# A change to a kernel

A Trainium2 kernel in raw Bass. Each change is traced through the code before it is run; then its result is given, and at the end why.

## The inputs

From the reference program:

~~~python
D_MODEL = 1024
BATCH = 1
SEQ = 512
DEPTH = 2
GROUP_WIDTH = 256
MIX_WIDTH = 4 * GROUP_WIDTH
Q_BLOCK = 128
EPS = 1e-6
D_FF = 2816
A_HEADS = 4
A_HEAD_DIM = 64
IDX_HEADS = 8
IDX_DIM = 32
TOPK_MAX = 256
REL_BUCKETS = 32
REL_MAX_DIST = 128
B_HEADS = 4
B_KEY_DIM = 32
B_VAL_DIM = 64
B_GATE_RANK = 16
B_GATE_TAU = 16.0
B_CHUNK = 64
C_CHANNELS = 256
C_KERNEL = 31
D_HEADS = 4
D_Q_RANK = 256
D_KV_RANK = 128
D_NOPE = 64
D_ROPE = 32
D_V = 64
D_QK = D_NOPE + D_ROPE
ROPE_THETA = 10000.0
IN_WIDTHS = (
    A_HEADS * A_HEAD_DIM, A_HEADS * A_HEAD_DIM, A_HEADS * A_HEAD_DIM,
    IDX_HEADS * IDX_DIM, IDX_DIM, IDX_HEADS,
    B_HEADS * B_KEY_DIM, B_HEADS * B_KEY_DIM, B_HEADS * B_VAL_DIM,
    B_GATE_RANK, B_HEADS * B_VAL_DIM,
    2 * C_CHANNELS,
    D_Q_RANK, D_KV_RANK, D_ROPE,
)
IN_WIDTH = sum(IN_WIDTHS)
N_EVEN = (DEPTH + 1) // 2
N_ODD = DEPTH // 2
HEAD_DIM = 64
ATT_HEADS = D_MODEL // (2 * HEAD_DIM)
ATT_WIDTH = ATT_HEADS * HEAD_DIM
ATT_BLOCK = 128
def setup_inputs(seed=0):
    out = dict(first_inputs(seed))
    for name, value in second_inputs(seed + 1).items():
        if name != "x":
            out[name + "_2"] = value
    return out
def setup_inputs(seed=0):
    import zlib
    import numpy as np
    out = dict(_drawn_inputs(seed))
    spreads = {}
    factors = {'a_q_norm': 6.361,
     'a_k_norm': 6.045,
     'd_qa_norm': 6.422,
     'd_kva_norm': 2.993,
     'd_q_norm': 6.984,
     'd_k_norm': 7.126,
     's5_a_re_2': 200.0,
     'rg_conv_b_2': 4.158,
     'rg_b_r_2': 64.0,
     'rg_b_i_2': 42.476,
     's5_a_im_2': 56.68,
     's5_log_dt_2': 60.368,
     's5_b_re_2': 64.0,
     's5_b_im_2': 64.0,
     's5_c_re_2': 64.0,
     's5_c_im_2': 64.0}
    for name, (base, spread) in spreads.items():
        noise = np.random.default_rng([zlib.crc32(name.encode()), seed]).standard_normal(out[name].shape)
        drawn = base * np.exp(spread * noise) if base else spread * noise
        out[name] = __import__('jax').numpy.asarray(drawn.astype(out[name].dtype))
    for name, factor in factors.items():
        out[name] = (out[name] * factor).astype(out[name].dtype)
    return out
~~~

## The kernel

This version passes the check below. Parts that the changes do not touch are left out, as marked.

~~~python
import math
from itertools import count
import numpy as np
import concourse.bass as bass
from concourse import mybir
from contextlib import ExitStack
F32 = mybir.dt.float32
F32R = mybir.dt.float32r
I32 = mybir.dt.int32
ALU = mybir.AluOpType
ACT = mybir.ActivationFunctionType
AX = mybir.AxisListType
P = 128
SEQ = 512
TB = SEQ // P
D = 1024
KD = D // P
FF = 2816
NF = FF // P
DEPTH = 2
# ... lines 21 to 23 left out
TOPK = min(256, SEQ // 4)
A_HEADS, A_DIM = 4, 64
IDX_HEADS, IDX_DIM = 8, 32
B_HEADS, B_KEY, B_VAL, B_CHUNK, B_RANK = 4, 32, 64, 64, 16
NCH = SEQ // B_CHUNK
# ... lines 29 to 31 left out
E_HEADS, E_DIM, E_ROPE = 8, 64, 16
# ... lines 33 to 35 left out
S5_Q = 4
GQ = SSM_G // S5_Q
LRU_TAPS = 4
# ... lines 39 to 125 left out
ROWS2 = [("rg_conv_b_2", 8), ("rg_b_r_2", 8), ("rg_b_i_2", 8), ("rg_lam_2", 8),
         ("rg_conv_w_2", 8 * LRU_TAPS)]
# ... lines 128 to 134 left out
RL, NRL = row_starts(LAYER_ROWS)
R2, NR2 = row_starts([("layers", DEPTH * NRL)] + ROWS2)
NR3 = DEPTH * TAPS * 2
Z_LABELS = ["cg0", "ca0", "cg1", "ca1", "br0", "br1", "iq0", "iq1", "ik", "misc", "aq0", "aq1", "ak0", "ak1", "dcq0", "dcq1",
            "dckv", "bq", "bk"]
# ... lines 140 to 145 left out
IDX_UNITS = [(tb, h) for tb in (3, 2, 1) for h in range(IDX_HEADS)]
Z_IDX = [0] * 10 + [3] * 6 + [2] * 3
# ... lines 148 to 154 stand in the diff
assert len(Z_TAPS) == len(Z_ROUNDS) == NZU and sum(Z_TAPS) == 2 * TAPS
Z_SEQ = []
_left = list(IDX_UNITS)
# ... lines 158 to 188 left out
class Stage:
# ... lines 190 to 192 left out
    def after(self):
        n = len(self.loads)
        return (self.units + n, self.splits + 1, self.results + self.result, self.ffns + self.is_ffn,
                [self.slots[q] + sum(l for m, l in enumerate(self.loads) if self.slot(m) == q) for q in range(SLOTS)])
    def slot(self, n):
        return (self.units + n) % SLOTS
    def loaded(self, n):
        q = self.slot(n)
        return 16 * (self.slots[q] + sum(l for m, l in enumerate(self.loads[:n + 1]) if self.slot(m) == q))
    def last_in(self, slots):
        return self.units + max(n for n in range(len(self.loads)) if self.slot(n) in slots) + 1
STAGES, _before = {}, (0, 0, 0, 0, [0] * SLOTS)
for _n in [(_k, _l) for _l in range(DEPTH) for _k in ("ffn1", "in", "out", "ffn2")] + [
        ("out", "even"), ("ffn", "even"), ("in", "odd"), ("out", "odd"), ("ffn", "odd")]:
    _ffn = _n[0].startswith("ffn")
    _loads = Z_LOADS if _n[0] == "in" and _n[1] != "odd" else [1] * (UNITS if _ffn else 2 * KD if _n[0] == "in" else KD)
    STAGES[_n] = Stage(_before, _loads, _n[0] != "in", _ffn)
# ... lines 210 to 217 left out
def pairs_to(t, j):
    return sum(4 if u in LATE_TURNS else 3 for u in range(t)) + j
def last_pairs_to(t):
    return sum(u not in LATE_TURNS for u in range(t)) + 1
# ... lines 222 to 224 left out
MEAN_M = DOWN_BANKS.index(MEAN_BANK)
FIN_BANKS = (0, 2, 5, 4)
# ... lines 227 to 233 stand in the diff
class Sem:
    def __init__(self, h, per, start):
        self.h, self.per, self.start = h, per, start
    def by(self, layer, k):
        return self.start + layer * self.per + k
# ... lines 239 to 241 left out
def program(nc, I, out):
    ctx = ExitStack()
    with ctx:
# ... lines 245 to 261 left out
        col2 = sb("col2", [P, NR2])
# ... lines 263 to 271 left out
        arena = sb("arena", [P, 46, SEQ])
# ... lines 273 to 285 left out
        pb = [ctx.enter_context(nc.psum_tensor(f"bank{i}", [P, SEQ], F32)) for i in range(8)]
        bias_dram = nc.dram_tensor("bias_by_distance", [A_HEADS, BIAS_N], F32, kind="Internal")
        def C(name):
            a, w = CONST_COLS[name]
            if a >= CONST_W - PRO_W:
                a -= CONST_W - PRO_W
                return arena[:, 12:14, :].rearrange("p t c -> p (t c)")[:, a:a + w]
            return cst[:, a:a + w]
        def T(n):
            return arena[:, n, :]
# ... lines 296 to 311 left out
        t_ab, t_qe, t_kdt, t_um = 23, 44, 42, 9
        t_o, t_osq, t_or = [10, 20], [39, 41], [2, 36]
# ... lines 314 to 321 left out
        def Sst(c):
            return scratch[:, (c - 1) // 2, ((c - 1) % 2) * 256:((c - 1) % 2) * 256 + 256]
# ... lines 324 to 329 left out
        b_values = arena[:, t_bv:t_bv + 2, :].rearrange("p t c -> p (t c)").rearrange("p (b c) -> p b c", b=TB)
# ... lines 331 to 336 left out
        e_q, e_k, e_v, e_u, e_cos, e_sin = 0, 4, 8, 12, 16, 17
# ... lines 338 to 352 left out
        rope_t = [T(32), T(33)]
# ... lines 354 to 361 left out
        spc = sb("spc", [P, 8, KD])
# ... lines 363 to 367 left out
        xpad = arena[:, 0:9, :].rearrange("p t c -> p (t c)")[:, 0:KD * (LRU_TAPS - 1 + SEQ)].rearrange(
# ... lines 369 to 411 left out
        top_max = sem("top_max", 3 * TOPK // 8)
        top_rep = sem("top_rep", 3 * TOPK // 8)
# ... lines 414 to 424 left out
        y_conv = sem("y_conv", 2)
# ... lines 426 to 434 left out
        u_msk = sem("u_msk", NCH - 1)
        s_ready = sem("s_ready", NCH - 1)
        at_ps = sem("at_ps", TB)
        at_sb = sem("at_sb", 2 * TB)
        o_ps = sem("o_ps", 2)
        o_sq = sem("o_sq", 2)
        on_ps = sem("on_ps", 2)
        on_ln = sem("on_ln", 2)
        on_r = sem("on_r", 2)
        o_n = sem("o_n", 2)
        y_b = sem("y_b", 2)
# ... lines 446 to 473 left out
        par = sem("par")
        par_act = sem("par_act")
        cd_ps = sem("cd_ps")
        cd_sb = sem("cd_sb")
        x_pow = sem("x_pow", 12)
# ... lines 479 to 499 left out
        rot_ps = sem("rot_ps")
        rot_s = sem("rot_s")
        rot_c = sem("rot_c")
        rot_ready = sem("rot_ready")
# ... lines 504 to 508 left out
        pad_zero = sem("pad_zero")
# ... lines 510 to 513 left out
        sp_step = sem("sp_step")
# ... lines 515 to 801 left out
        def pe_z(pe, st):
            ni = 0
            for n, t in enumerate(Z_SEQ):
# ... lines 805 to 843 left out
                else:
                    pe.e.wait_ge(mn_ln.h, mn_ln.by(pe.l, 6))
                    for q in range(Z_TOK):
# ... lines 847 to 850 left out
                        for r in range(2):
                            k = 2 * q + r
                            for tb in range(TB):
                                cols = slice(tb * P, (tb + 1) * P)
# ... lines 855 to 871 left out
                nc.tensor.matmul(bank, C("blk64"), T(t_zsq[i]), start=True, stop=True).then_inc(mn_ps.h, 1)
# ... lines 873 to 906 left out
        def pe_mixers(pe):
# ... lines 908 to 910 left out
            for i in range(8 + 1):
# ... lines 912 to 930 left out
                if i == 1:
# ... lines 932 to 935 left out
                    for tb in range(TB):
# ... lines 937 to 950 left out
                if i == 6:
                    pe.e.wait_ge(dr_s.h, dr_s.by(pe.l, 5))
                    pe.e.wait_ge(conv_sq.h, conv_sq.by(pe.l, 2))
# ... lines 954 to 978 stand in the diff
                if i < U:
                    ops["ready"](pe, i)
# ... lines 981 to 1012 left out
                if u >= 0 and u % 8 == 7:
# ... lines 1014 to 1017 left out
                    for tb in range(TB):
# ... lines 1019 to 1030 left out
            return T(t_bm[BM.index(u) % 3])[:, 0:(tb + 1) * P], 0
        def hyb_v(m, h, b):
            t = t_dv if m == "D" else t_av
# ... lines 1034 to 1045 stand in the diff
                eng.e.wait_ge(dh_ready.h, dh_ready.by(eng.l, h + 1))
                eng.e.wait_ge(dn_x.h, dn_x.by(eng.l, 5 + h))
            if m == "A" and h == 0 and tb == 0:
                eng.e.wait_ge(mn_x.h, mn_x.by(eng.l, 4))
                eng.e.wait_ge(pro_sb.h, 4 + 2 + A_HEADS)
            if u in BM:
                eng.e.wait_ge(att_bm.h, att_bm.by(eng.l, BM.index(u) + 1))
# ... lines 1053 to 1058 left out
        E_UNITS = [("E", h, tb) for h in range(E_HEADS) for tb in range(TB)]
        e_vv = arena[:, e_v:e_v + 4, :]
        def even_qk(m, h):
            r = 64 * (h % 2)
            return T(e_q + h // 2)[r:r + 64, :], T(e_k + h // 2)[r:r + 64, :]
        def even_ready(eng, u):
            if u == 0:
                eng.e.wait_ge(glu_sb.h, 4)
            m, h, tb = E_UNITS[u]
            if tb == 0 and h % 2 == 0:
                eng.e.wait_ge(rot_ready.h, 2 * (h // 2) + 2)
            if u == 0:
                eng.e.wait_ge(ez_sb.h, len(E_Z))
        EVEN = dict(qk=even_qk, mask=lambda m, h, tb, u: (C("lnmult")[:, SEQ - (tb + 1) * P:], 0),
                    v=lambda m, h, b: e_vv[:, b, h * E_DIM:(h + 1) * E_DIM], ready=even_ready)
        def pe_even(pe, norms):
            inc = [0, 0]
            nz = 0
            for t in E_SEQ:
# ... lines 1078 to 1123 left out
                elif t[0] == "v":
# ... lines 1125 to 1130 left out
                    for g in range(GQ):
                        cols = slice(g * S5_N, (g + 1) * S5_N)
# ... lines 1133 to 1217 left out
        def _(e):
# ... lines 1219 to 1260 left out
            pe_out(pe, STAGES["out", "even"], Y_EVEN, att_free)
# ... lines 1262 to 1265 left out
            pe_out(pe, STAGES["out", "odd"], Y_ODD, lambda pe, m: None)
            pe_mean(pe, post_turn(2), 2)
            pe_ffn(pe, STAGES["ffn", "odd"], n + 3)
            pe_mean(pe, post_turn(3), 3)
            for n in range(2 * TB):
                q, tb = n // TB, n % TB
# ... lines 1272 to 1278 left out
        def act_squares(act, n):
            nc.scalar.preload_act_table_set(LN_EXP)
            for k in range(KD):
                act.e.wait_ge(x_ready.h, n * KD + (k + 1))
                nc.scalar.activation(T(SQ + k), x[:, k, :], ACT.Square).then_inc(sq_done.h, 1)
        def act_norm(act, n, st=None):
            act_squares(act, n)
            act.e.wait_ge(norm_ps.h, turn(n) + 1)
            nc.scalar.activation(T(RT), pb[MEAN_BANK][:, :], ACT.Ln, bias=C("eps")).then_inc(norm_ln.h, 1)
# ... lines 1288 to 1295 stand in the diff
            if n == 0:
                act_units(act, st, 0, 2)
            else:
                for j, k in enumerate(order):
# ... lines 1300 to 1302 left out
                    nc.scalar.activation(xn_hi[:, k, :], x[:, k, :], ACT.Identity, scale=g(k)).then_inc(xn_hi_ready.h, 1)
                    nc.scalar.activation(T(SQ + j), x[:, k, :], ACT.Square).then_inc(sq_done.h, 1)
# ... lines 1305 to 1309 left out
            nc.scalar.activation(gain_r, gain_r, ACT.Exp, scale=-0.5).then_inc(norm_r.h, 1)
            if n == 0:
                for k in range(KD):
                    nc.scalar.activation(xn_hi[:, k, :], x[:, k, :], ACT.Identity, scale=g(k)).then_inc(xn_hi_ready.h, 1)
                for h in range(A_HEADS):
                    act.e.wait_ge(pro_ps.h, KD + 4 + 2 + h + 1)
                    nc.scalar.activation(bias[:, h, :], pb[4 + h][:, :], ACT.Copy).then_inc(pro_sb.h, 1)
                act_units(act, st, 2, 4)
            nc.scalar.preload_act_table(ACT.Silu if st.is_ffn else ACT.Gelu_apprx_tanh)
        def chunk_hi(st, k):
            return (z_hi if st in Z_STAGES else xn_hi)[:, k, :]
        def split_unit(slot):
            nc.scalar.activation(w_hi[:, slot, :, :].rearrange("p k c -> p (k c)"), wunit[:, slot, :], ACT.Copy).then_inc(u_hi.h, 1)
# ... lines 1323 to 1346 left out
        def rstd(act, src, dst, ln, r, k):
            nc.scalar.activation(dst, src, ACT.Ln, bias=C("eps")[0:dst.shape[0], :]).then_inc(ln.h, 1)
            act.e.wait_ge(ln.h, ln.by(act.l, k))
            nc.scalar.activation(dst, dst, ACT.Exp, scale=-0.5).then_inc(r.h, 1)
# ... lines 1351 to 1362 left out
        def act_z(act, st):
# ... lines 1364 to 1367 left out
            for n, t in enumerate(Z_SEQ):
# ... lines 1369 to 1377 left out
                elif t[0] == "iw":
                    act.e.wait_ge(z_ps.h, z_ps.by(act.l, 1))
                    nc.scalar.activation(wA, bank[:, 0:32], ACT.Copy,
                                         scale=float((IDX_DIM * IDX_HEADS) ** -0.5)).then_inc(z_sb.h, 1)
                elif t[0] == "z":
# ... lines 1383 to 1392 left out
                    else:
                        f = {"br": ACT.Silu, "cg": ACT.Sigmoid}.get(label[:2], ACT.Copy)
                        scale = float(B_KEY ** -0.5) if label == "bq" else 1.0
# ... lines 1396 to 1427 left out
        def act_mixers(act):
            for i in range(8 + 1):
                if i < 8:
# ... lines 1431 to 1434 left out
                    if i in (4, 5):
                        nc.scalar.activation(T(t_hsq[i % 2])[64:96, :], T(t_kpe)[64:96, :], ACT.Square)
                    nc.scalar.activation(T(t_hsq[i % 2])[0:w, :], pb[i % 2][0:w, :], ACT.Square).then_inc(dh_sq.h, 1)
                    nc.scalar.activation(T(t_hraw[i % 2])[0:w, :], pb[i % 2][0:w, :], ACT.Copy).then_inc(dh_sq.h, 1)
                if i >= 1:
# ... lines 1440 to 1445 left out
                    rstd(act, pb[2][0:D_QK, :], T(t_hr[u % 2])[0:D_QK, :], dn_ln, dn_r, u + 1)
                if i == 1:
                    act.e.wait_ge(kt_ps.h, kt_ps.by(act.l, 1))
                    nc.scalar.activation(T(t_kdt), pb[7][:, :], ACT.Copy).then_inc(kt_sb.h, 1)
                if i == 2:
                    for q in range(2):
                        act.e.wait_ge(dv_ps.h, dv_ps.by(act.l, q + 1))
                        act.e.wait_ge(g_exp.h, g_exp.by(act.l, 4))
                        nc.scalar.activation(T(t_dv + q), pb[4 + q][:, :], ACT.Copy).then_inc(dv_sb.h, 1)
                if i == 4:
                    for ct in range(2):
                        act.e.wait_ge(conv.h, conv.by(act.l, TAPS * (ct + 1)))
                        nc.scalar.activation(T(t_csq[ct]), T(t_hc[ct]), ACT.Square).then_inc(conv_sq.h, 1)
                if i == 7:
                    act.e.wait_ge(mn_ps.h, mn_ps.by(act.l, 7))
                    rstd(act, pb[3][:, :], T(t_cr), mn_ln, mn_r, 7)
            act.e.wait_ge(mn_x.h, mn_x.by(act.l, 11))
            for ct in range(2):
                nc.scalar.activation(y[:, 4 + ct, :], T(t_hc[ct]), ACT.Silu).then_inc(y_conv.h, 1)
# ... lines 1465 to 1476 stand in the diff
                if first:
                    first(act, i)
                if i < U:
# ... lines 1480 to 1484 left out
                    nc.scalar.activation(p_buf(units, i)[:, 0:N], pb[(0, 1, 4)[i % 3]][:, 0:N], ACT.Exp,
                                         bias=nmax[:, c:c + 1], accum_out=psum_[:, c:c + 1]).then_inc(att_exp.h, 1)
                u = i - 4
                if 0 <= u < U:
# ... lines 1489 to 1495 left out
                    nc.scalar.activation(o_buf(units, p)[:, a:a + 64], pb[6 + u % 2][:, a:a + 64], ACT.Identity,
                                         scale=rsum[:, u % 4:u % 4 + 1]).then_inc(att_on.h, 1)
                u = i - 6
                if u >= 0 and u % 8 == 7:
                    act.e.wait_ge(att_y.h, att_y.by(act.l, u // 8 + 1))
                    o = pb[5][:, :]
                    nc.scalar.activation(xn_hi[:, ytile(u // 8), :], o, ACT.Copy).then_inc(xn_hi_ready.h, 1)
                    nc.scalar.activation(y[:, ytile(u // 8), :], o, ACT.Copy).then_inc(y_att.h, 1)
                if 6 <= i < 10:
                    mixed(act, i - 6)
                    k = order[i - 6]
                    nc.scalar.activation(xn_hi[:, k, :], y[:, k, :], ACT.Copy).then_inc(xn_hi_ready.h, 1)
# ... lines 1508 to 1512 left out
        def act_units(act, st, a, b):
            for n in range(a, b):
                act.e.wait_ge(u_in[st.slot(n)].h, st.loaded(n))
# ... lines 1516 to 1530 stand in the diff
            act.e.wait_ge(par.h, 3)
            nc.scalar.activation(pow_e, pow_e, ACT.Exp).then_inc(par_act.h, 1)
            act.e.wait_ge(par.h, 9)
            nc.scalar.activation(c_sin, c_fr, ACT.Sin, scale=TWO_PI).then_inc(par_act.h, 1)
            nc.scalar.activation(c_cos, c_f2, ACT.Sin, scale=TWO_PI).then_inc(par_act.h, 1)
            act.e.wait_ge(par.h, 15)
            nc.scalar.activation(pow_s, pow_s, ACT.Sin, scale=TWO_PI).then_inc(par_act.h, 1)
            nc.scalar.activation(pow_c, pow_c, ACT.Sin, scale=TWO_PI).then_inc(par_act.h, 1)
# ... lines 1539 to 1541 left out
            for t in E_SEQ:
                if t[0] == "z":
# ... lines 1544 to 1552 left out
                    if n == "v":
                        act.e.wait_ge(q_pow.h, 3 * S5_Q)
                        nc.scalar.activation(e_vv[:, 2 * c:2 * c + 2, (b % 2) * 256:(b % 2 + 1) * 256],
                                             bank[:, :].rearrange("p (q c) -> p q c", q=2), ACT.Copy).then_inc(ez_sb.h, 1)
                    else:
                        dst = T(dict(u=e_u, q=e_q, k=e_k)[n] + i)
# ... lines 1559 to 1562 left out
                        nc.scalar.activation(dst, src, ACT.Copy,
                                             scale=float(E_DIM ** -0.5) if n == "q" else 1.0).then_inc(ez_sb.h, 1)
# ... lines 1565 to 1603 left out
        def act_post(act, m, st):
            nc.scalar.preload_act_table_set(LN_EXP)
            for k in range(KD):
# ... lines 1607 to 1610 left out
                nc.scalar.activation(T(SQ + k), down_bank(k), ACT.Square).then_inc(sq_done.h, 1)
# ... lines 1612 to 1614 left out
            nc.scalar.activation(T(RT2), T(RT2), ACT.Exp, scale=-0.5).then_inc(norm_r.h, 1)
        def act_gates(act, b):
            for g in range(2):
                for m in (2 * b, 2 * b + 1):
                    act.e.wait_ge(og_ps.h, 4 * b + 2 * g + m % 2 + 1)
                    bcol = R2["rg_b_i_2" if g else "rg_b_r_2"] + m
                    nc.scalar.activation(T((o_i if g else o_r) + m), pb[4 + 2 * g + m % 2][:, :], ACT.Sigmoid,
                                         bias=col2[:, bcol:bcol + 1]).then_inc(og_sb.h, 1)
        def act_decay(act, half):
            act.e.wait_ge(og_sb.h, 2 * KD // 2 * (half + 1))
            act.e.wait_ge(sp_step.h, SP_STEPS)
            ks = range(LRU_HALF * half, LRU_HALF * (half + 1))
            for k in ks:
                if half:
                    act.e.wait_ge(o_b.h, k - LRU_HALF + 1)
                nc.scalar.activation(o_fac[k % LRU_HALF], T(o_r + k), ACT.Tanh, scale=spc[:, 7, k:k + 1]).then_inc(o_th.h, 1)
            for k in ks:
                act.e.wait_ge(o_th.h, k + 1)
                nc.scalar.activation(T(o_r + k), T(o_r + k), ACT.Exp, scale=spc[:, 7, k:k + 1]).then_inc(o_a.h, 1)
        def act_sqrt(act, half):
            for k in range(LRU_HALF * half, LRU_HALF * (half + 1)):
# ... lines 1636 to 1643 stand in the diff
                act_units(act, st, n + 4, min(n + 5, 2 * KD))
                if n in GATES_AT:
# ... lines 1646 to 1654 left out
            for k in range(KD):
# ... lines 1656 to 1658 left out
                nc.scalar.activation(xn_hi[:, k, :], T(o_xc + k), ACT.Copy).then_inc(xn_hi_ready.h, 1)
                act_units(act, then, k + 2, min(k + 3, SLOTS))
            act_units(act, then, SLOTS, KD)
            act_units(act, STAGES["ffn", "odd"], 0, 2)
# ... lines 1663 to 1801 left out
        def dve_units(dve, st, a, b):
            for n in range(a, b):
                dve.e.wait_ge(u_hi.h, st.units + n + 1)
                split_rest(st.slot(n))
# ... lines 1806 to 1827 left out
        TOP_N = TOPK // 8
        def dve_top(dve, first, end):
            for nt in range(first, min(end, 3 * TOP_N)):
                tb, r = 3 - nt // TOP_N, nt % TOP_N
                if r:
                    dve.e.wait_ge(top_rep.h, top_rep.by(dve.l, nt))
                else:
                    dve.e.wait_ge(idx_mask.h, idx_mask.by(dve.l, 4 - tb))
                nc.vector.max(m8, score(tb)).then_inc(top_max.h, 1)
                dve.e.wait_ge(top_max.h, top_max.by(dve.l, nt + 1))
                nc.vector.match_replace(score(tb), m8, score(tb), SENTINEL).then_inc(top_rep.h, 1)
                if r == TOP_N - 1:
                    dve.e.wait_ge(top_rep.h, top_rep.by(dve.l, nt + 1))
                    nc.vector.tensor_scalar(score(tb), score(tb), 0.9 * SENTINEL, NEG, ALU.is_gt, ALU.mult).then_inc(top_done.h, 1)
# ... lines 1842 to 1856 left out
        def dve_z_gate(dve):
# ... lines 1858 to 1868 left out
            mid = b[:, :, B_CHUNK // 2 - 1:B_CHUNK // 2].to_broadcast([P, NCH, B_CHUNK])
            end = b[:, :, B_CHUNK - 1:B_CHUNK].to_broadcast([P, NCH, B_CHUNK])
# ... lines 1871 to 1886 left out
        def dve_z(dve, st):
            ni = nc_ = nt = 0
            for n in range(2, NZU):
                dve_units(dve, st, n, n + 1)
# ... lines 1891 to 1896 left out
                    dve_z_gate(dve)
                dve_z_norm(dve, Z_NORMED.get(n, ()))
# ... lines 1899 to 1905 stand in the diff
            nc.vector.tensor_tensor(um, pb[6 + c % 2][:, 0:256], C("headblk"), ALU.mult).then_inc(u_msk.h, 1)
            dve.e.wait_ge(u_msk.h, u_msk.by(dve.l, c + 1))
            if c == 0:
                dve.e.sem_inc(s_ready.h, 1)
            else:
                dve.e.wait_ge(s_ready.h, s_ready.by(dve.l, c))
                nc.vector.scalar_tensor_tensor(out=Sst(c + 1), in0=Sst(c), scalar=glast[:, c:c + 1], in1=um,
                                               op0=ALU.mult, op1=ALU.add).then_inc(s_ready.h, 1)
        def dve_inside(dve, tb):
            dve.e.wait_ge(at_ps.h, at_ps.by(dve.l, tb + 1))
            for q in range(2):
# ... lines 1917 to 1919 left out
                nc.vector.tensor_tensor(att_diag[r, tb, :, r], src, tri, ALU.mult).then_inc(at_sb.h, 1)
        def dve_mixers(dve):
            for n, (e_, t) in enumerate(((T(t_qe), t_bq), (W(w_e1), t_bq), (W(w_e2), t_bk))):
# ... lines 1923 to 1930 left out
            for i in range(8 + 1):
# ... lines 1932 to 1960 left out
                if 1 <= i < NCH:
# ... lines 1962 to 1964 left out
                if i == 7:
                    dve.e.wait_ge(mn_r.h, mn_r.by(dve.l, 7))
                    for ct in range(2):
# ... lines 1968 to 1979 stand in the diff
                                               in1=T(t_or[pr]), op0=ALU.mult, op1=ALU.mult).then_inc(o_n.h, 1)
        def dve_attention(dve, units, st, order, then, first=None):
            U = len(units)
            for i in range(U + 2):
# ... lines 1984 to 2007 left out
                if 15 <= i < 15 + SLOTS:
                    dve_units(dve, st, i - 15, i - 14)
# ... lines 2010 to 2041 left out
        def dve_even(dve):
            V = nc.vector
            ts, tt, stt = V.tensor_scalar, V.tensor_tensor, V.scalar_tensor_tensor
# ... lines 2045 to 2047 left out
                return c.unsqueeze(1).to_broadcast([P, 2 * S5_L, SSM_G])
            def wide(c):
                return c.unsqueeze(2).to_broadcast([P, SSM_G, SSM_C])
# ... lines 2051 to 2056 stand in the diff
            done(2)
            tt(pw, powers, steps(c_ard), ALU.mult).then_inc(par.h, 1)
            ts(c_t1, c_th, float(1 / (2 * math.pi)), None, ALU.mult).then_inc(par.h, 1)
            done(4)
            ts(c_n, c_t1, MAGIC, None, ALU.add).then_inc(par.h, 1)
            done(5)
            ts(c_n, c_n, MAGIC, None, ALU.subtract).then_inc(par.h, 1)
# ... lines 2064 to 2066 left out
            ts(c_t2, c_fr, 0.25, None, ALU.is_gt).then_inc(par.h, 1)
            done(8)
            stt(c_f2, c_fr, 0.25, c_t2, ALU.add, ALU.subtract).then_inc(par.h, 1)
            tt(pa, powers, steps(c_fr), ALU.mult).then_inc(par.h, 1)
            done(10)
            ts(pow_c, pow_a, MAGIC, None, ALU.add).then_inc(par.h, 1)
            done(11)
            ts(pow_c, pow_c, MAGIC, None, ALU.subtract).then_inc(par.h, 1)
            done(12)
            tt(pow_s, pow_a, pow_c, ALU.subtract).then_inc(par.h, 1)
            done(13)
# ... lines 2078 to 2084 stand in the diff
            tt(c_nim, c_r, c_sin, ALU.mult).then_inc(par.h, 1)
            tt(c_den, c_are, c_are, ALU.mult).then_inc(par.h, 1)
            tt(c_t1, c_aim, c_aim, ALU.mult).then_inc(par.h, 1)
# ... lines 2088 to 2090 left out
            V.reciprocal(c_den, c_den).then_inc(par.h, 1)
# ... lines 2092 to 2103 left out
            ts(c_sfre, c_fre, C("sgn")[:, 0:1], None, ALU.mult).then_inc(par.h, 1)
            done(30)
            ts(c_sfim, c_fim, C("sgn")[:, 0:1], None, ALU.mult).then_inc(par.h, 1)
# ... lines 2107 to 2111 left out
            tt(b2, bb, wide(c_sfre), ALU.mult).then_inc(par.h, 1)
            tt(t2, ba, wide(c_fim), ALU.mult).then_inc(par.h, 1)
            done(34)
# ... lines 2115 to 2121 stand in the diff
            for i in range(S5_Q):
                gs = slice(GQ * i, GQ * (i + 1))
# ... lines 2124 to 2126 left out
                tt(xq, ar, v1, ALU.mult).then_inc(x_pow.h, 1)
                if i:
                    dve.e.wait_ge(x_pow.h, 3 * i)
                tt(s5_xt, ai, v2, ALU.mult).then_inc(x_pow.h, 1)
                dve.e.wait_ge(x_pow.h, 3 * i + 2)
                tt(xq, xq, s5_xt, ALU.add).then_inc(x_pow.h, 1)
            ts(c_t1, c_fr, float(S5_L), None, ALU.mult).then_inc(par.h, 1)
            done(41)
            ts(c_n, c_t1, MAGIC, None, ALU.add).then_inc(par.h, 1)
            done(42)
            ts(c_n, c_n, MAGIC, None, ALU.subtract).then_inc(par.h, 1)
# ... lines 2138 to 2145 left out
            ts(s5_cos, s5_sin, MAGIC, None, ALU.add).then_inc(par.h, 1)
            done(46)
            ts(s5_cos, s5_cos, MAGIC, None, ALU.subtract).then_inc(par.h, 1)
# ... lines 2149 to 2151 left out
            ts(s5_cos, s5_sin, 0.25, None, ALU.is_gt).then_inc(par.h, 1)
# ... lines 2153 to 2162 left out
            for q in range(2):
                red = (T(45), W(10))[q]
                if q == 0:
                    V.tensor_copy(ang, T(e_pos).bitcast(I32)).then_inc(tab.h, 1)
                    dve.e.wait_ge(tab.h, next(tab_n))
                    ts(ang, ang, C("freq"), None, ALU.mult).then_inc(tab.h, 1)
                    dve.e.wait_ge(tab.h, next(tab_n))
                    ts(rnd, ang, float(1 / (2 * math.pi)), MAGIC, ALU.mult, ALU.add).then_inc(tab.h, 1)
                    dve.e.wait_ge(tab.h, next(tab_n))
                else:
                    ts(rnd, ang, float(1 / (2 * math.pi)), 0.25, ALU.mult, ALU.add).then_inc(tab.h, 1)
                    dve.e.wait_ge(tab.h, next(tab_n))
                    ts(rnd, rnd, MAGIC, None, ALU.add).then_inc(tab.h, 1)
                    dve.e.wait_ge(tab.h, next(tab_n))
                ts(rnd, rnd, MAGIC, None, ALU.subtract).then_inc(tab.h, 1)
                dve.e.wait_ge(tab.h, next(tab_n))
                stt(red, rnd, -C1, ang, ALU.mult, ALU.add).then_inc(tab.h, 1)
                dve.e.wait_ge(tab.h, next(tab_n))
                stt(red, rnd, -C2, red, ALU.mult, ALU.add).then_inc(tab.h, 1)
                dve.e.wait_ge(tab.h, next(tab_n))
                stt(red, rnd, -C3, red, ALU.mult, ALU.add).then_inc(tab.h, 1)
                dve.e.wait_ge(tab.h, next(tab_n))
                if q:
                    ts(red, red, float(np.float32(math.pi / 2)), None, ALU.add).then_inc(tab.h, 1)
                    dve.e.wait_ge(tab.h, next(tab_n))
                lim = float(np.nextafter(np.float32(math.pi), np.float32(0)))
                ts(red, red, lim, -lim, ALU.min, ALU.max).then_inc(tab.h, 1)
                dve.e.wait_ge(tab.h, next(tab_n))
# ... lines 2191 to 2194 left out
            def rotated(i):
                a0, (a1, a2) = s5_h[i], s5_a[i % 2]
# ... lines 2197 to 2203 stand in the diff
                    dve.e.wait_ge(q_pow.h, 3 * S5_Q)
                tt(a0, pb[2 + i % 2][:, :], s5_cos[:, i, :], ALU.mult).then_inc(s5_rot.h, 1)
# ... lines 2206 to 2212 left out
                for g in range(GQ):
                    cols = slice(g * S5_N, (g + 1) * S5_N)
                    r = c_r8[:, GQ * i + g:GQ * i + g + 1].to_broadcast([P, S5_N])
                    ins = V.tensor_tensor_scan(a1[:, cols], r, a0[:, cols], 0.0, ALU.mult, ALU.add)
# ... lines 2217 to 2219 left out
                tt(a2, a1, s5_sin[:, i, :], ALU.mult).then_inc(s5_g.h, 1)
            for i in range(S5_Q):
# ... lines 2222 to 2252 stand in the diff
            dve.e.wait_ge(sp_step.h, next(sp_n))
            tt(S[3], S[1], S[3], ALU.mult).then_inc(sp_step.h, 1)
            dve.e.wait_ge(sp_step.h, next(sp_n))
            tt(S[4], S[3], S[3], ALU.mult).then_inc(sp_step.h, 1)
            dve.e.wait_ge(sp_step.h, next(sp_n))
            ts(S[5], S[4], 1 / 19, None, ALU.mult).then_inc(sp_step.h, 1)
            dve.e.wait_ge(sp_step.h, next(sp_n))
            for o in (17, 15, 13, 11, 9, 7, 5, 3):
                stt(S[5], S[5], 1 / o, S[4], ALU.add, ALU.mult).then_inc(sp_step.h, 1)
                dve.e.wait_ge(sp_step.h, next(sp_n))
            stt(S[5], S[5], 1.0, S[3], ALU.add, ALU.mult).then_inc(sp_step.h, 1)
            dve.e.wait_ge(sp_step.h, next(sp_n))
            ts(S[2], S[2], 0.0, None, ALU.max).then_inc(sp_step.h, 1)
            dve.e.wait_ge(sp_step.h, next(sp_n))
            stt(S[6], S[5], 2.0, S[2], ALU.mult, ALU.add).then_inc(sp_step.h, 1)
            dve.e.wait_ge(sp_step.h, next(sp_n))
# ... lines 2269 to 2274 stand in the diff
                    dve.e.wait_ge(cv.h, LRU_TAPS * (k + 1))
                    tt(xpad[:, k, 0:SEQ], T(o_r + k), T(o_r + k), ALU.mult).then_inc(o_a2.h, 1)
                for k in range(LRU_HALF * half, LRU_HALF * (half + 1)):
                    dve.e.wait_ge(o_a2.h, k + 1)
                    fac = o_fac[k % LRU_HALF]
                    stt(fac, xpad[:, k, 0:SEQ], 1.0, fac, ALU.add, ALU.mult).then_inc(o_q.h, 1)
            def scans(half):
# ... lines 2282 to 2284 left out
                for k in range(LRU_HALF * half, LRU_HALF * (half + 1)):
# ... lines 2286 to 2289 left out
                    V.tensor_tensor_scan(T(o_xc + k), T(o_r + k), T(o_i + k), 0.0, ALU.mult, ALU.add).then_inc(o_h.h, 1)
            st = STAGES["in", "odd"]
            dve.e.wait_ge(norm_r.h, turn(3 * DEPTH + 2) + 1)
            for n in range(2 * KD):
                k = n
                dve.e.wait_ge(unit_ps.h, st.units + n + 1)
                dst = xpad[:, n, LRU_TAPS - 1:] if n < KD else T(o_gel + n - KD)
# ... lines 2297 to 2408 left out
        def pool_mixers(pool):
# ... lines 2410 to 2421 left out
            for pr in range(2):
                pool.e.wait_ge(o_n.h, o_n.by(pool.l, pr + 1))
                nc.gpsimd.tensor_tensor(y[:, 2 + pr, :], T(t_o[pr]), T(t_br[pr]), ALU.mult).then_inc(y_b.h, 1)
# ... lines 2425 to 2434 left out
        def pool_even(pool):
            G = nc.gpsimd
# ... lines 2437 to 2443 stand in the diff
                qm = s5_qm[:, gs, :].rearrange("p g (t c) -> p g t c", c=SSM_C)
                d1, d2 = [T(t).rearrange("p (g c) -> p g c", c=SSM_C)[:, gs, :].unsqueeze(2).to_broadcast([P, GQ, S5_L, SSM_C])
# ... lines 2446 to 2452 left out
            for i in range(8):
                t = T((e_q if i % 2 == 0 else e_k) + i // 2)
                pool.e.wait_ge(rot_ps.h, i + 1)
                tt(t, t, T(e_cos), ALU.mult).then_inc(rot_c.h, 1)
# ... lines 2457 to 2460 left out
        def pool_odd(pool):
            st = STAGES["in", "odd"]
# ... lines 2463 to 2506 left out
    I = {n[3:]: nc.dram_tensor(n, a.shape, mybir.dt.from_np(a.dtype), kind="ExternalInput").ap()
         for n, a in arrays.items()}
# ... lines 2509 to 2512 left out
~~~

## The check

Each version is built for the chip and then run in the instruction-level simulator with its race detector on. The run must end, and the outputs must be finite and agree with the reference within bounds. A version can fail by a data race, a semaphore race, a deadlock, NaN or inf, wrong values, a read of memory that it has not written, or a refusal by the build. The simulator fills memory that was never written with NaN and refuses most reads of bytes that still belong to an earlier tile. The race detector takes semaphore waits and drains, with what follows from them, as order. Queue order serves between TensorE's matmuls and transposes, except in the row-tile case below; on another engine it does not order a compute instruction's write after an earlier compute instruction's read, whatever the distance. It also counts as data races, when nothing orders them, two engines on one PSUM bank and 32-partition quadrant, reads included; two matmuls from different row tiles of one tiling mode into one bank and quadrant; and two Pool instructions in which different Q7 cores both read or both write the same 16 partitions, the cores being counted from each operand's start partition. A wait on an engine's compute instruction covers its earlier compute instructions. Most reads of SBUF or PSUM bytes last written under another tensor's name are refused, padding included.

## Change 1, to the kernel above

~~~diff
--- before.py
+++ after.py
@@ -148,7 +148,7 @@
 Z_TAPS = [0] * 4 + [6] * 8 + [4] * 2 + [3] * 2 + [0] * 7
 Z_ROUNDS = [0] * 14 + [1] * 2 + [3, 2, 2, 2, 2, 3, 5]
 Z_MEANS = {"dcq0": (0, 1), "dcq1": (2, 3), "dckv": (4,), "bq": (5,)}
-Z_RSTD = {"dcq1": (0,), "dckv": (1,), "bq": (2, 3), "bk": (4, 5)}
+Z_RSTD = {"dcq1": (0, 1), "dckv": (2, 3), "bq": (4, 5)}
 Z_NORMED = {18: (0,), 19: (1,), 20: (2, 3), 21: (4, 5), 22: (6,)}
 MEAN_BANKS = (5, 6, 7, 4, 5, 6)
 assert len(Z_IDX) == len(Z_LABELS) and sum(Z_IDX) == len(IDX_UNITS)
@@ -227,7 +227,7 @@
 IN_BANKS = (0, 2, 1, 3)
 Z_STAGES = [STAGES["in", _l] for _l in range(DEPTH)]
 E_HALF = [(STAGES["out", "even"].slot(0) // 2 + _b) % 2 for _b in range(len(E_BLOCKS) + 2)]
-Y_HYB, Y_EVEN, Y_ODD = [2, 3, 4, 5, 6, 7, 0, 1], [4, 5, 6, 7, 0, 1, 2, 3], list(range(KD))
+Y_HYB, Y_EVEN, Y_ODD = [4, 5, 2, 3, 6, 7, 0, 1], [4, 5, 6, 7, 0, 1, 2, 3], list(range(KD))
 X1 = (1 + 3 * DEPTH) * KD
 IDX_POS = [n for n, t in enumerate(Z_SEQ) if t[0] == "idx"]
 N_ROW_DMAS = len(ROWS1) + DEPTH * (len(LAYER_ROWS) + 3) + len(ROWS2) + 1 + 4
@@ -954,25 +954,25 @@
                     nc.tensor.matmul(pb[3][:, :], C("mean256"), T(t_csq[0]), start=True, stop=False)
                     nc.tensor.matmul(pb[3][:, :], C("mean256"), T(t_csq[1]), start=False, stop=True).then_inc(mn_ps.h, 1)
             pe.e.wait_ge(dh_sq.h, dh_sq.by(pe.l, 16))
+            pe.e.wait_ge(at_sb.h, at_sb.by(pe.l, 2 * TB))
             for pr in range(2):
                 for tb in range(TB):
-                    pe.e.wait_ge(at_sb.h, at_sb.by(pe.l, 2 * (tb + 1)))
                     for q in range(2):
                         h = 2 * pr + q
-                        nc.tensor.matmul(pb[pr][64 * q:64 * q + 64, tb * P:(tb + 1) * P], b_values[:, tb, h * B_VAL:(h + 1) * B_VAL],
+                        nc.tensor.matmul(pb[4 + pr][64 * q:64 * q + 64, tb * P:(tb + 1) * P], b_values[:, tb, h * B_VAL:(h + 1) * B_VAL],
                                          att_diag[:, tb, h, :], start=(tb == 0), stop=False, skip_group_check=True)
             for pr in range(2):
                 for c in range(1, NCH):
                     cols = slice(c * B_CHUNK, (c + 1) * B_CHUNK)
                     pe.e.wait_ge(s_ready.h, s_ready.by(pe.l, c))
-                    mm = nc.tensor.matmul(pb[pr][:, cols], Sst(c)[:, pr * P:(pr + 1) * P], T(t_qe)[:, cols],
+                    mm = nc.tensor.matmul(pb[4 + pr][:, cols], Sst(c)[:, pr * P:(pr + 1) * P], T(t_qe)[:, cols],
                                           start=False, stop=True, skip_group_check=True)
                 mm.then_inc(o_ps.h, 1)
-            pe_out_mean(pe, 0)
         def pe_out_mean(pe, pr):
-            pe.e.wait_ge(o_sq.h, o_sq.by(pe.l, pr + 1))
-            pe.e.wait_ge(u_msk.h, u_msk.by(pe.l, NCH - 1))
-            nc.tensor.matmul(pb[6 + pr][:, :], C("blk64"), T(t_osq[pr]), start=True, stop=True).then_inc(on_ps.h, 1)
+            pe.e.wait_ge(o_sq.h, o_sq.by(pe.l, 2))
+            if pr:
+                pe.e.wait_ge(on_ln.h, on_ln.by(pe.l, 1))
+            nc.tensor.matmul(pb[5][:, :], C("blk64"), T(t_osq[pr]), start=True, stop=True).then_inc(on_ps.h, 1)
         def pe_attention(pe, units, ops):
             U = len(units)
             for i in range(U + 6):
@@ -1034,12 +1034,13 @@
             v = arena[:, t:t + 2, :].rearrange("p t c -> p (t c)").rearrange("p (b c) -> p b c", b=TB)
             return v[:, b, h * 64:(h + 1) * 64]
         def hyb_ready(eng, u):
-            if u == 1:
-                pe_out_mean(eng, 1)
+            if u in (3, 5):
+                pe_out_mean(eng, (u - 3) // 2)
             if u == 2:
+                eng.e.wait_ge(o_sq.h, o_sq.by(eng.l, 1))
                 eng.e.wait_ge(dn_ln.h, dn_ln.by(eng.l, 8))
                 eng.e.wait_ge(mn_ln.h, mn_ln.by(eng.l, 7))
-            if u == 3:
+            if u == 8:
                 eng.e.wait_ge(on_ln.h, on_ln.by(eng.l, 2))
             m, h, tb = HYB_UNITS[u]
             if m == "D" and tb == 0:
@@ -1288,8 +1289,9 @@
             act.e.wait_ge(norm_ln.h, turn(n) + 1)
             nc.scalar.activation(T(RT), T(RT), ACT.Exp, scale=-0.5).then_inc(norm_r.h, 1)
             if st:
-                nc.scalar.preload_act_table(ACT.Sigmoid)
                 for k in range(KD):
+                    if k == KD - 1:
+                        nc.scalar.preload_act_table(ACT.Sigmoid)
                     act.e.wait_ge(xn_ready.h, XN_READY[n] + k + 1)
                     nc.scalar.activation(chunk_hi(st, k), xn[:, k, :], ACT.Copy).then_inc(xn_hi_ready.h, 1)
         def act_late_norm(act, n, st, g, order=tuple(range(KD))):
@@ -1465,12 +1467,13 @@
             nc.scalar.preload_act_table_set(LN_EXP)
             for pr in range(2):
                 act.e.wait_ge(o_ps.h, o_ps.by(act.l, pr + 1))
-                nc.scalar.activation(T(t_osq[pr]), pb[pr][:, :], ACT.Square)
-                nc.scalar.activation(T(t_o[pr]), pb[pr][:, :], ACT.Copy).then_inc(o_sq.h, 1)
+                nc.scalar.activation(T(t_osq[pr]), pb[4 + pr][:, :], ACT.Square)
+                nc.scalar.activation(T(t_o[pr]), pb[4 + pr][:, :], ACT.Copy).then_inc(o_sq.h, 1)
         def hyb_out_factor(act, i):
-            if i in (1, 2):
-                act.e.wait_ge(on_ps.h, on_ps.by(act.l, i))
-                rstd(act, pb[6 + i - 1][:, :], T(t_or[i - 1]), on_ln, on_r, i)
+            if i in (4, 6):
+                pr = (i - 4) // 2
+                act.e.wait_ge(on_ps.h, on_ps.by(act.l, pr + 1))
+                rstd(act, pb[5][:, :], T(t_or[pr]), on_ln, on_r, pr + 1)
         def act_attention(act, units, ytile, st, order, mixed, then, first=None):
             U = len(units)
             for i in range(U + 6):
@@ -1516,15 +1519,17 @@
                 split_unit(st.slot(n))
         def hyb_mixed(act, n):
             if n < 2:
-                act.e.wait_ge(y_b.h, y_b.by(act.l, n + 1))
+                act.e.wait_ge(y_conv.h, y_conv.by(act.l, n + 1))
             else:
-                act.e.wait_ge(y_conv.h, y_conv.by(act.l, n - 1))
+                act.e.wait_ge(y_b.h, y_b.by(act.l, n - 1))
         def even_mixed(act, n):
             act.e.wait_ge(y_ssm.h, n + 1)
         TWO_PI = 6.283185
         def act_even(act):
             act.e.wait_ge(pro_sb.h, 2 + 4)
             nc.scalar.activation(c_dt, c_ldt, ACT.Exp).then_inc(par_act.h, 1)
+            act.e.wait_ge(sp_step.h, 2)
+            nc.scalar.activation(spc[:, 1, :], spc[:, 0, :], ACT.Exp, scale=-1.0).then_inc(par_act.h, 1)
             act.e.wait_ge(par.h, 2)
             nc.scalar.activation(c_r, c_ard, ACT.Exp).then_inc(par_act.h, 1)
             nc.scalar.activation(c_r8, c_ard, ACT.Exp, scale=float(S5_L)).then_inc(par_act.h, 1)
@@ -1636,8 +1641,6 @@
                 act.e.wait_ge(o_q.h, k + 1)
                 nc.scalar.activation(o_fac[k % LRU_HALF], o_fac[k % LRU_HALF], ACT.Sqrt, scale=-1.0).then_inc(o_sqrt.h, 1)
         def act_odd(act):
-            act.e.wait_ge(sp_step.h, 2)
-            nc.scalar.activation(spc[:, 1, :], spc[:, 0, :], ACT.Exp, scale=-1.0).then_inc(par_act.h, 1)
             act.e.wait_ge(pad_zero.h, 1)
             st, then = STAGES["in", "odd"], STAGES["out", "odd"]
             for n in range(2 * KD):
@@ -1899,7 +1902,9 @@
                 dve_top(dve, nt, nt + Z_ROUNDS[n])
                 nt += Z_ROUNDS[n]
         HEAD_TOP = sum(Z_ROUNDS)
-        HEAD_PART = 2
+        HEAD_ROUNDS = [2, 2, 1, 1, 1, 1, 1, 1, 1]
+        HEAD_END = HEAD_TOP + sum(HEAD_ROUNDS)
+        END_ROUNDS = 4
         def dve_chunk(dve, c):
             dve.e.wait_ge(u_ps.h, u_ps.by(dve.l, c + 1))
             um = Sst(1) if c == 0 else T(t_um)[:, (c % 2) * 256:(c % 2) * 256 + 256]
@@ -1968,12 +1973,14 @@
                         col = RL["c_norm"] + ct
                         nc.vector.scalar_tensor_tensor(out=T(t_hc[ct]), in0=T(t_hc[ct]), scalar=cur[:, col:col + 1], in1=T(t_cr),
                                                        op0=ALU.mult, op1=ALU.mult).then_inc(mn_x.h, 1)
-                top = HEAD_TOP + i * HEAD_PART
-                dve_top(dve, top, top + HEAD_PART)
-            dve_top(dve, top + HEAD_PART, 3 * TOP_N)
+                top = HEAD_TOP + sum(HEAD_ROUNDS[:i])
+                dve_top(dve, top, top + HEAD_ROUNDS[i])
+            dve_top(dve, HEAD_END, HEAD_END + END_ROUNDS)
         def hyb_out_norm(dve, i):
-            if i in (2, 3):
-                pr = i - 2
+            top = HEAD_END + END_ROUNDS + i - 2
+            dve_top(dve, top, top + 1)
+            if i in (5, 7):
+                pr = (i - 5) // 2
                 col = RL["b_out_norm"]
                 dve.e.wait_ge(on_r.h, on_r.by(dve.l, pr + 1))
                 nc.vector.scalar_tensor_tensor(out=T(t_o[pr]), in0=T(t_o[pr]), scalar=cur[:, col:col + 1],
@@ -2051,6 +2058,13 @@
             powers = C("powers").unsqueeze(2).to_broadcast([P, 2 * S5_L, SSM_G])
             pa, ps, pc, pw = [t.rearrange("p (i g) -> p i g", g=SSM_G) for t in (pow_a, pow_s, pow_c, pow_e)]
             dve.e.wait_ge(pro_sb.h, 2 + 4)
+            sp_n = count(1)
+            lam = col2[:, R2["rg_lam_2"]:R2["rg_lam_2"] + KD]
+            S = [spc[:, i, :] for i in range(8)]
+            ts(S[2], lam, -1.0, None, ALU.mult).then_inc(sp_step.h, 1)
+            dve.e.wait_ge(sp_step.h, next(sp_n))
+            tt(S[0], lam, S[2], ALU.max).then_inc(sp_step.h, 1)
+            dve.e.wait_ge(sp_step.h, next(sp_n))
             dve.e.wait_ge(par_act.h, 1)
             tt(c_th, c_aim, c_dt, ALU.mult).then_inc(par.h, 1)
             tt(c_ard, c_are, c_dt, ALU.mult).then_inc(par.h, 1)
@@ -2078,7 +2092,7 @@
             ts(pow_c, pow_s, 0.25, None, ALU.is_gt).then_inc(par.h, 1)
             done(14)
             stt(pow_c, pow_s, 0.25, pow_c, ALU.add, ALU.subtract).then_inc(par.h, 1)
-            dve.e.wait_ge(par_act.h, 6)
+            dve.e.wait_ge(par_act.h, 7)
             tt(c_nre, c_r, c_cos, ALU.mult).then_inc(par.h, 1)
             done(16)
             ts(c_nre, c_nre, 1.0, None, ALU.subtract).then_inc(par.h, 1)
@@ -2115,7 +2129,7 @@
             tt(b1, b1, t1, ALU.add).then_inc(par.h, 1)
             done(36)
             tt(b2, b2, t2, ALU.subtract).then_inc(par.h, 1)
-            dve.e.wait_ge(par_act.h, 8)
+            dve.e.wait_ge(par_act.h, 9)
             tt(T(e_ar), pow_e, pow_c, ALU.mult).then_inc(par.h, 1)
             tt(T(e_ai), pow_e, pow_s, ALU.mult).then_inc(par.h, 1)
             done(40)
@@ -2197,7 +2211,7 @@
                 dve.e.wait_ge(v_ps.h, i + 1)
                 if i == 0:
                     dve.e.wait_ge(tab_sin.h, 2)
-                    dve.e.wait_ge(par_act.h, 3)
+                    dve.e.wait_ge(par_act.h, 4)
                 if i == 1:
                     dve.e.wait_ge(tab_sin.h, 4)
                 if i == 2:
@@ -2222,31 +2236,7 @@
                 rotated(i)
             state(S5_Q - 1)
             dve.e.wait_ge(q_pow.h, 3 * S5_Q)
-            for i in range(8 + 1):
-                if i < 8:
-                    dve.e.wait_ge(rot_ps.h, i + 1)
-                    if i >= 2:
-                        dve.e.wait_ge(rot_ready.h, i - 1)
-                    tt(rope_t[i % 2], pb[2 + 2 * (i % 2)][:, :], T(e_sin), ALU.mult).then_inc(rot_s.h, 1)
-                if i >= 1:
-                    u = i - 1
-                    t = T((e_q if u % 2 == 0 else e_k) + u // 2)
-                    dve.e.wait_ge(rot_s.h, u + 1)
-                    dve.e.wait_ge(rot_c.h, u + 1)
-                    tt(t, t, rope_t[u % 2], ALU.add).then_inc(rot_ready.h, 1)
-        def dve_odd(dve):
-            V = nc.vector
-            ts, tt, stt = V.tensor_scalar, V.tensor_tensor, V.scalar_tensor_tensor
-            dve_units(dve, STAGES["in", "odd"], 2, 4)
-            V.memset(xpad[:, :, 0:LRU_TAPS - 1], 0.0).then_inc(pad_zero.h, 1)
-            sp_n = count(1)
-            lam = col2[:, R2["rg_lam_2"]:R2["rg_lam_2"] + KD]
-            S = [spc[:, i, :] for i in range(8)]
-            ts(S[2], lam, -1.0, None, ALU.mult).then_inc(sp_step.h, 1)
-            dve.e.wait_ge(sp_step.h, next(sp_n))
-            tt(S[0], lam, S[2], ALU.max).then_inc(sp_step.h, 1)
-            dve.e.wait_ge(sp_step.h, next(sp_n))
-            dve.e.wait_ge(par_act.h, 9)
+            dve.e.wait_ge(par_act.h, 2)
             ts(S[3], S[1], 2.0, None, ALU.add).then_inc(sp_step.h, 1)
             dve.e.wait_ge(sp_step.h, next(sp_n))
             V.reciprocal(S[3], S[3]).then_inc(sp_step.h, 1)
@@ -2269,6 +2259,23 @@
             ts(S[7], S[6], -8.0, None, ALU.mult).then_inc(sp_step.h, 1)
             dve.e.wait_ge(sp_step.h, next(sp_n))
             assert next(sp_n) == SP_STEPS + 1
+            for i in range(8 + 1):
+                if i < 8:
+                    dve.e.wait_ge(rot_ps.h, i + 1)
+                    if i >= 2:
+                        dve.e.wait_ge(rot_ready.h, i - 1)
+                    tt(rope_t[i % 2], pb[2 + 2 * (i % 2)][:, :], T(e_sin), ALU.mult).then_inc(rot_s.h, 1)
+                if i >= 1:
+                    u = i - 1
+                    t = T((e_q if u % 2 == 0 else e_k) + u // 2)
+                    dve.e.wait_ge(rot_s.h, u + 1)
+                    dve.e.wait_ge(rot_c.h, u + 1)
+                    tt(t, t, rope_t[u % 2], ALU.add).then_inc(rot_ready.h, 1)
+        def dve_odd(dve):
+            V = nc.vector
+            ts, tt, stt = V.tensor_scalar, V.tensor_tensor, V.scalar_tensor_tensor
+            dve_units(dve, STAGES["in", "odd"], 2, 4)
+            V.memset(xpad[:, :, 0:LRU_TAPS - 1], 0.0).then_inc(pad_zero.h, 1)
             def squares(half):
                 for k in range(LRU_HALF * half, LRU_HALF * (half + 1)):
                     dve.e.wait_ge(o_a.h, k + 1)
@@ -2437,7 +2444,7 @@
             tt = G.tensor_tensor
             pool.e.wait_ge(norm_ps.h, 3 * DEPTH + 1)
             G.memset(s5_tm, 0.0).then_inc(t_zero.h, 1)
-            pool.e.wait_ge(par.h, 40)
+            pool.e.wait_ge(x_pow.h, 3 * S5_Q)
             pool.e.wait_ge(cd_sb.h, 2)
             for i in range(S5_Q):
                 gs = slice(GQ * i, GQ * (i + 1))
~~~

### Trace

**Step 1. The hunks, in order.**
1. `Z_RSTD`: the six z rstds sit under dcq1, dckv and bq. Touches `mn_ps`, `mn_ln`, `mn_r` and `MEAN_BANKS`.
2. `Y_HYB`: the order of the y tiles becomes 4, 5, 2, 3, 6, 7, 0, 1.
3. `pe_mixers` tail and `pe_out_mean`: B outputs move from banks 0/1 to 4/5, both means go to bank 5, the `at_sb` wait is hoisted, and the `u_msk` wait is gone.
4. `hyb_ready`: means at u = 3 and 5; waits on `o_sq` at 2 and on `on_ln` at 8.
5. `act_norm`: the Sigmoid preload moves to the last chunk.
6. `hyb_out_factor` and the reads before it: banks 4/5; rstd at i = 4 and 6.
7. `hyb_mixed`: `y_conv` first, then `y_b`.
8. `act_even`/`act_odd`: the Exp on `spc[:, 1]` moves to second place on `par_act`.
9. `HEAD_ROUNDS`, `END_ROUNDS`, `hyb_out_norm`: the top-k rounds are spread into attention; norms at i = 5 and 7.
10. `dve_even`/`dve_odd`: the softplus chain moves; `par_act` waits are renumbered.
11. `pool_even`: `par` 40 becomes `x_pow` 12.

**Step 2. Z_RSTD.** Means are issued as dcq0:(0,1), dcq1:(2,3), dckv:(4), bq:(5), into banks 5, 6, 7, 4, 5, 6. ACT now does 0,1 at dcq1, 2,3 at dckv, 4,5 at bq. Each rstd follows a mean issued at the same or an earlier label. Could mean 5 at bq need an rstd that comes later? Its bank 6 was last used by mean 1, whose Ln is now at dcq1. Mean 4 reuses bank 5 of mean 0, also at dcq1. The sequence stays 1..6, so `rstd`'s `ln.by(act.l, k)` keeps its meaning. The tail's `mn_ln.by(pe.l, 6)` is reached at bq. The destination tiles and the position of the call inside a label are in lines left out.

**Step 3. B outputs in banks 4 and 5.** Who used those banks before? `act_mixers` at i = 2 copies `pb[4 + q]` into `t_dv`. The PE waits for `dh_sq` 16, which ACT increments at i = 7, after those copies, and a wait covers the earlier ones. The inside products read by `dve_inside` may sit there too; their bank is left out, but `at_sb.by(pe.l, 2 * TB)` = 8 now precedes the first write, and the DVE's eight increments come after all those reads. The accumulation uses `start=(tb == 0)` on partitions 0–63 and 64–127 separately. By the Trainium skill's PSUM page the flag clears bits over the written quadrants of the bank, so the two halves do not disturb one another.

**Step 4. The removed `u_msk` wait.** Banks 6/7 are read by `dve_chunk` for c = 0..6, and attention's PV writes `pb[6 + u % 2]`. Does anything still order them? The PE's last loop waits for `s_ready` at c = 1..7. `s_ready` 7 is the increment of the `scalar_tensor_tensor` of `dve_chunk(6)`, which follows `u_msk.by(dve.l, 7)`. That carries the same order as the removed wait.

**Step 5. Banks in attention.** Scores go to `(0, 1, 4)[i % 3]`. Banks 0 and 1 at i = 0, 1 were last read by ACT's Square and Copy of `pb[i % 2]`; `dh_sq` 16 orders those. Bank 4 is first written at i = 2, where `o_sq` 1 is now awaited: the Copy of bank 4 carries it and the Square precedes it on ACT. Bank 5: the first mean, at u = 3, waits for `o_sq` 2, so both reads of bank 5 are done. The second mean, at u = 5, waits for `on_ln` 1, the only read of the first. The attention output in bank 5 is written under `u % 8 == 7` with u = i − 5, so at i = 12; the `on_ln` 2 wait at u = 8 precedes it. `mn_ln` 7 and `dn_ln` 8 still guard banks 2/3 at u = 2.

**Step 6. Can that interleaving lock?** The mean at PE i = 3 waits for `o_sq` 2, given by ACT before its loop. ACT i = 4 needs `on_ps` 1 (PE i = 3). PE i = 5 needs `on_ln` 1 from the start of ACT i = 4, which needs exp 0..3. DVE i = 5 needs `on_r` 1 from ACT i = 4. ACT i = 6 needs `on_ps` 2 from PE i = 5. PE i = 8 needs `on_ln` 2 from ACT i = 6. DVE i = 7 needs ACT i = 6. ACT i = 8 and 9 need `y_b` 1 and 2, which follow DVE i = 5 and 7. Every edge goes to an equal or earlier turn.

**Step 7. `hyb_mixed`.** With `order[i - 6]` at i = 6..9: tiles 4, 5, 2, 3. `y_conv` writes y[4 + ct], awaited as n + 1 = 1, 2; `y_b` writes y[2 + pr], awaited as n − 1 = 1, 2. They agree. The weight order of the out stage is in lines left out.

**Step 8. Top-k rounds.** `TOPK` = 128, `TOP_N` = 16, 48 rounds in all. `sum(Z_ROUNDS)` = 2 + 3 + 2 + 2 + 2 + 2 + 3 + 5 = 21. `HEAD_ROUNDS` adds 11: 32. `END_ROUNDS` covers 32..35. Then `top = 36 + i - 2`: i = 2 gives 36, i = 13 gives 47; above that `min(end, 3 * TOP_N)` empties the range. Is the helper also called for i = 0 and 1? That would give 34 and 35 again: extra removals on tb = 1 and two surplus increments. The call is in lines 1984–2007, left out. The old body acted only at i = 2, 3, so a guard on i ≥ 2 would not have changed it, and the constant matches one exactly. It stays open, as does whether the mask for tb = 1 is consumed only after i = 13.

**Step 9. Tile lifetimes.** `t_osq` 39/41 is now read until PE i = 5, `t_or` 2/36 is written at ACT i = 4, 6, and `t_o` 10/20 lives until Pool's multiply after DVE i = 7. Probability and mask buffers are defined in omitted lines, so overlap with them cannot be decided here.

**Step 10. Softplus move.** ACT's order on `par_act`: c_dt 1, spc 2, c_r 3, c_r8 4, pow_e 5, c_sin 6, c_cos 7, pow_s 8, pow_c 9. The waits 6→7, 8→9 and 3→4 are shifted correctly; the new wait 2 covers spc[:, 1]. ACT waits for `sp_step` 2, which the DVE reaches before it waits for `par_act` 1, so no cycle. `spc` is a tensor of its own. `sp_n` is created once, and the closing assert still sees the same number of steps. `act_decay` still waits for `SP_STEPS`, so ACT's reads of spc[:, 7] are ordered. `col2` also holds the layers' rows; its writer is not printed, but the new read stands behind `pro_sb` 6.

**Step 11. Pool and preload.** `x_pow` reaches 3·4 = 12 after `par` 40 on the DVE queue, so the new wait is stronger. The printed power loop waits only on `x_pow`, so no printed cycle arises. The preload now precedes only the last Copy; the ScalarE page says copy is filler in every set, so the other copies need no switch.

**Step 12. Weighing.** No printed line yields a fault. The riskiest new access is PV's write of banks 6/7 without the `u_msk` wait, closed by `s_ready.by(pe.l, c)` at c = 7. What remains is the hidden call of `hyb_out_norm` at i < 2, which would give wrong values or a race, and tile reuse over the longer lifetimes. The forecast is a pass.

Verdict before the run: it passes the check (chance of passing: 72 in 100).

### Result

The version failed with a data race.

~~~text
RaceCondition: Single-core race (core 0)
READ(arena) without proper synchronization with prior op WRITE(arena) which is DVE instruction #425, but this READ is only synchronized with DVE instructions through #424.
Prior Instruction I-12828 : DVE MatchReplace wait:S[top_max]>=36 out=[dt.float32@arena_set+17792:[[23552, 128], [1, 256]]] in=[dt.float32@small_set+32:[[64, 128], [1, 8]], dt.float32@arena_set+17792:[[23552, 128], [1, 256]]] imm_value=-3e+38  update:S[top_rep]++1
Current Instruction I-12832 : DVE Max wait:S[top_rep]>=34 out=[dt.float32@small_set+32:[[64, 128], [1, 8]]] in=[dt.float32@arena_set+17792:[[23552, 128], [1, 256]]]  update:S[top_max]++1
~~~

## Trying a fix

Step 8 left this open: `hyb_out_norm` runs at i = 0. MatchReplace with `top_max` >= 36 is round 35; Max with `top_rep` >= 34 is round 34 again, so its wait misses round 35's write. The index must start at round 36.

~~~diff
--- before.py
+++ after.py
@@ -1978,5 +1978,5 @@
             dve_top(dve, HEAD_END, HEAD_END + END_ROUNDS)
         def hyb_out_norm(dve, i):
-            top = HEAD_END + END_ROUNDS + i - 2
+            top = HEAD_END + END_ROUNDS + i
             dve_top(dve, top, top + 1)
             if i in (5, 7):
~~~

Turn 0 now gives round 36, whose Max waits for `top_rep` 36, and turn 11 gives round 47; later turns are empty. Every round runs once, so `top_max` and `top_rep` end at 48. Rounds come no earlier than in the original, where all preceded attention. What remains is reuse of the longer-lived `t_osq`, `t_or` and `t_o` tiles, in left-out lines, which the first fault may have hidden. Chance of passing: 82 in 100.

The patched version passed the check.

The pass bears out that the repeated rounds were the fault, and the check reports no second one behind them; the tile reuse rests on that pass, since its lines are left out. The patched version was not run on a chip. The patch cures the fault and adds no wait. It gives up the change's placing of the one-per-turn rounds at turns 2 to 13: they now run at 0 to 11. "`top_rep` end at 48" holds for the first layer; with `DEPTH` = 2 both counts reach 96.

## Why change 1 failed

`dve_top` is safe only if its rounds come once each, in order, because the first wait of each round with r > 0 counts on the increment of the round before. Before the change, consecutive ranges protected these lines. The Trainium skill's VectorE page agrees: DRAIN does not make a same-engine read-after-write safe. A chip would be harmed too (not run): tb = 1 would get 18 rounds of eight instead of 16, and the surplus increments would leave later waits two short.

The trace in hindsight. Step 8 went wrong. It computed the fault, "That would give 34 and 35 again", then left it open because "a guard on i ≥ 2 would not have changed it, and the constant matches one exactly". The forecast of a pass leaned on a guard in the caller.

The printed code pointed the other way. The old body filtered for itself with `if i in (2, 3):`, the old `hyb_out_factor` filtered with `if i in (1, 2):`, and the sibling call in `act_attention` is a plain `if first:` / `first(act, i)` for every i. The DVE loop `for i in range(U + 2)` starts at 0 as well. The helper's own filter was the guard, and the change put the new call above it.

Step 8 also stopped at removals and increments. It did not put the repeated round into the wait of `dve_top`, which was already met. Step 12 weighed this as residual doubt. The other counts of step 8 hold: 21 + 11 = 32, then 32 to 35.

To carry over. When a change adds work to a per-turn helper above the helper's own filter on i, evaluate the new index at every turn that the filter used to skip, the first turn included. Where a numbered chain waits on its own count, check that every number is issued exactly once and in order.
